# Even-layer prologue: x transposes spread over six PSUM banks, hi/lo splits read straight from PSUM, and row sums of squares taken before the transpose

A Trainium2 kernel in raw Bass, reviewed for correctness before it was run.

## The reference

~~~python
import math
import jax, jax.numpy as jnp
from jax import lax
import numpy as np
D_MODEL = 1024
BATCH = 1
SEQ = 512
DEPTH = 2
EXPAND = 2
D_INNER = EXPAND * D_MODEL
HEAD_DIM = 64
ROPE_THETA = 500000.0
ROPE_DIM = HEAD_DIM // 4
BLOCK = 128
EPS = 1e-6
DA_WIDTH = D_INNER // 2
DA_VDIM = 2 * HEAD_DIM
DA_HEADS = DA_WIDTH // DA_VDIM
HG_WIDTH = D_INNER - DA_WIDTH
HG_EXPAND = 128
HG_HEADS = HG_WIDTH // HG_EXPAND
HG_CHUNK = 64
SW_HEADS = D_INNER // HEAD_DIM
SW_KV_HEADS = SW_HEADS // 8
SW_WINDOW = 128
N_EVEN = (DEPTH + 1) // 2
N_ODD = DEPTH // 2
EVEN_SIZES = (DA_WIDTH, DA_WIDTH, DA_WIDTH, DA_WIDTH,
              HG_WIDTH, HG_WIDTH, HG_WIDTH, HG_WIDTH, HG_WIDTH)
ODD_SIZES = (D_INNER, SW_KV_HEADS * HEAD_DIM, SW_KV_HEADS * HEAD_DIM, D_INNER)
EVEN_IN = sum(EVEN_SIZES)
ODD_IN = sum(ODD_SIZES)
kernel_name = "hybrid_diffattn_hgrn2_swa_encoder"
def rmsnorm(x, w):
    xf = x.astype(jnp.float32)
    y = xf * lax.rsqrt(jnp.mean(xf * xf, axis=-1, keepdims=True) + EPS)
    return (y * w.astype(jnp.float32)).astype(x.dtype)
def split_cols(t, sizes):
    idx = [int(v) for v in np.cumsum(sizes)[:-1]]
    return jnp.split(t, idx, axis=-1)
def rope_tables(seq):
    inv = ROPE_THETA ** (-jnp.arange(0, ROPE_DIM, 2, dtype=jnp.float32) / ROPE_DIM)
    ang = jnp.arange(seq, dtype=jnp.float32)[:, None] * inv[None, :]
    return jnp.cos(ang), jnp.sin(ang)
def partial_rope(x, cos, sin):
    c = cos[None, :, None, :].astype(x.dtype)
    s = sin[None, :, None, :].astype(x.dtype)
    x1 = x[..., :ROPE_DIM // 2]
    x2 = x[..., ROPE_DIM // 2:ROPE_DIM]
    return jnp.concatenate([x1 * c - x2 * s, x2 * c + x1 * s, x[..., ROPE_DIM:]], axis=-1)
def differential_attention(q, k, v, lam_p, lam_init, subln_w, cos, sin):
    B, S, _ = q.shape
    H = DA_HEADS
    n = S // BLOCK
    q = partial_rope(q.reshape(B, S, 2 * H, HEAD_DIM), cos, sin).reshape(B, S, H, 2, HEAD_DIM)
    k = partial_rope(k.reshape(B, S, 2 * H, HEAD_DIM), cos, sin).reshape(B, S, H, 2, HEAD_DIM)
    v = v.reshape(B, S, H, DA_VDIM)
    lp = lam_p.astype(jnp.float32)
    lam = jnp.exp(jnp.sum(lp[0] * lp[1])) - jnp.exp(jnp.sum(lp[2] * lp[3])) + lam_init
    scale = HEAD_DIM ** -0.5
    qb = q.reshape(B, n, BLOCK, H, 2, HEAD_DIM).transpose(1, 0, 2, 3, 4, 5)
    def one_block(qx):
        s = jnp.einsum('bqhcd,bkhcd->bhcqk', qx, k, preferred_element_type=jnp.float32) * scale
        p = jax.nn.softmax(s, axis=-1)
        a = p[:, :, 0] - lam * p[:, :, 1]
        return jnp.einsum('bhqk,bkhv->bqhv', a.astype(v.dtype), v)
    o = lax.map(one_block, qb).transpose(1, 0, 2, 3, 4).reshape(B, S, H, DA_VDIM)
    o = rmsnorm(o, subln_w) * (1.0 - lam_init)
    return o.reshape(B, S, DA_WIDTH)
def hgrn2_chunk_scan(q, log_f, k, v):
    B, S, H, dk = q.shape
    dv = v.shape[-1]
    C = HG_CHUNK
    n = S // C
    def to_chunks(t):
        return t.reshape(B, n, C, H, t.shape[-1]).transpose(1, 0, 3, 2, 4)
    qc, gc, kc, vc = to_chunks(q), to_chunks(log_f), to_chunks(k), to_chunks(v)
    G = jnp.cumsum(gc, axis=3)
    tril = jnp.tril(jnp.ones((C, C), dtype=bool))[None, None, :, :, None]
    def step(state, xs):
        qb, Gb, kb, vb = xs
        diff = Gb[:, :, :, None, :] - Gb[:, :, None, :, :]
        decay = jnp.exp(jnp.where(tril, diff, -jnp.inf))
        A = jnp.einsum('bhtd,bhsd,bhtsd->bhts', qb, kb, decay)
        o = jnp.einsum('bhts,bhsv->bhtv', A, vb)
        o = o + jnp.einsum('bhtd,bhdv->bhtv', qb * jnp.exp(Gb), state)
        g_last = Gb[:, :, -1]
        k_dec = kb * jnp.exp(g_last[:, :, None, :] - Gb)
        new_state = jnp.exp(g_last)[..., None] * state + jnp.einsum('bhsd,bhsv->bhdv', k_dec, vb)
        return new_state, o
    s0 = jnp.zeros((B, H, dk, dv), jnp.float32)
    _, o = lax.scan(step, s0, (qc, G, kc, vc))
    return o.transpose(1, 0, 3, 2, 4).reshape(B, S, H, dv)
def hgrn2_bidirectional(q, f_fwd, f_bwd, i, lb, norm_w):
    B, S, _ = q.shape
    shp = (B, S, HG_HEADS, HG_EXPAND)
    qf = jax.nn.silu(q.astype(jnp.float32)).reshape(shp)
    vf = i.astype(jnp.float32).reshape(shp)
    def gates(z, lb_d):
        z = z.astype(jnp.float32).reshape(shp)
        lb_d = lb_d.reshape(HG_HEADS, HG_EXPAND)
        log_f = jnp.logaddexp(jnp.log(lb_d), jnp.log1p(-lb_d) + jax.nn.log_sigmoid(z))
        key = (1.0 - lb_d) * jax.nn.sigmoid(-z)
        return log_f, key
    lf_f, k_f = gates(f_fwd, lb[0])
    o_f = hgrn2_chunk_scan(qf, lf_f, k_f, vf)
    lf_b, k_b = gates(f_bwd, lb[1])
    rev = lambda t: jnp.flip(t, axis=1)
    o_b = rev(hgrn2_chunk_scan(rev(qf), rev(lf_b), rev(k_b), rev(vf)))
    o = rmsnorm(o_f + o_b, norm_w)
    return o.reshape(B, S, HG_WIDTH).astype(q.dtype)
def window_gqa_with_sink(q, k, v, sink, cos, sin):
    B, S, _ = q.shape
    Hkv = SW_KV_HEADS
    G = SW_HEADS // Hkv
    n = S // BLOCK
    q = partial_rope(q.reshape(B, S, SW_HEADS, HEAD_DIM), cos, sin)
    k = partial_rope(k.reshape(B, S, Hkv, HEAD_DIM), cos, sin)
    v = v.reshape(B, S, Hkv, HEAD_DIM)
    def banded(t):
        tp = jnp.pad(t, ((0, 0), (BLOCK, BLOCK), (0, 0), (0, 0))).reshape(B, n + 2, BLOCK, Hkv, HEAD_DIM)
        band = jnp.concatenate([tp[:, :-2], tp[:, 1:-1], tp[:, 2:]], axis=2)
        return band.transpose(1, 0, 2, 3, 4)
    qb = q.reshape(B, n, BLOCK, Hkv, G, HEAD_DIM).transpose(1, 0, 2, 3, 4, 5)
    kb, vb = banded(k), banded(v)
    sink_g = sink.astype(jnp.float32).reshape(Hkv, G)[None, :, :, None, None]
    q_idx = jnp.arange(BLOCK)[:, None]
    k_off = jnp.arange(3 * BLOCK)[None, :] - BLOCK
    in_window = jnp.abs(k_off - q_idx) <= SW_WINDOW
    scale = HEAD_DIM ** -0.5
    def one_block(args):
        blk, qx, kx, vx = args
        s = jnp.einsum('bqhgd,bkhd->bhgqk', qx, kx, preferred_element_type=jnp.float32) * scale
        key_pos = blk * BLOCK + k_off
        valid = in_window & (key_pos >= 0) & (key_pos < S)
        s = jnp.where(valid, s, -jnp.inf)
        m = jnp.maximum(jnp.max(s, axis=-1, keepdims=True), sink_g)
        p = jnp.exp(s - m)
        p = p / (jnp.sum(p, axis=-1, keepdims=True) + jnp.exp(sink_g - m))
        return jnp.einsum('bhgqk,bkhd->bqhgd', p.astype(vx.dtype), vx)
    o = lax.map(one_block, (jnp.arange(n), qb, kb, vb))
    return o.transpose(1, 0, 2, 3, 4, 5).reshape(B, S, SW_HEADS * HEAD_DIM)
def even_layer(x, norm_w, w_in, w_out, lam_p, lam_init, subln_w, hg_norm_w, lb, cos, sin):
    h = rmsnorm(x, norm_w)
    proj = jnp.einsum('bsd,de->bse', h, w_in)
    qa, ka, va, ga, qh, ffw, fbw, ih, gh = split_cols(proj, EVEN_SIZES)
    oa = differential_attention(qa, ka, va, lam_p, lam_init, subln_w, cos, sin) * jax.nn.silu(ga)
    ob = hgrn2_bidirectional(qh, ffw, fbw, ih, lb, hg_norm_w) * jax.nn.silu(gh)
    return jnp.einsum('bse,ed->bsd', jnp.concatenate([oa, ob], axis=-1), w_out)
def odd_layer(x, norm_w, w_in, w_out, sink, cos, sin):
    h = rmsnorm(x, norm_w)
    proj = jnp.einsum('bsd,de->bse', h, w_in)
    qc, kc, vc, gc = split_cols(proj, ODD_SIZES)
    oc = window_gqa_with_sink(qc, kc, vc, sink, cos, sin) * jax.nn.silu(gc)
    return jnp.einsum('bse,ed->bsd', oc, w_out)
def setup_inputs(seed: int = 0) -> dict:
    key = jax.random.key(seed)
    ks = jax.random.split(key, 16)
    f32 = jnp.float32
    nrm = lambda k, shp, sc: jax.random.normal(k, shp, f32) * sc
    return {
        "x": nrm(ks[0], (BATCH, SEQ, D_MODEL), 1.0),
        "norm_even": 1.0 + nrm(ks[1], (N_EVEN, D_MODEL), 0.02),
        "w_in_even": nrm(ks[2], (N_EVEN, D_MODEL, EVEN_IN), D_MODEL ** -0.5),
        "lambda_qk": nrm(ks[3], (N_EVEN, 4, HEAD_DIM), 0.1),
        "subln_w": 1.0 + nrm(ks[4], (N_EVEN, DA_VDIM), 0.02),
        "hgrn_norm_w": 1.0 + nrm(ks[5], (N_EVEN, HG_EXPAND), 0.02),
        "hgrn_lb_logits": nrm(ks[6], (2, N_EVEN, HG_WIDTH), 0.5),
        "w_out_even": nrm(ks[7], (N_EVEN, D_INNER, D_MODEL), D_INNER ** -0.5),
        "norm_odd": 1.0 + nrm(ks[8], (N_ODD, D_MODEL), 0.02),
        "w_in_odd": nrm(ks[9], (N_ODD, D_MODEL, ODD_IN), D_MODEL ** -0.5),
        "sink_logits": nrm(ks[10], (N_ODD, SW_HEADS), 0.5),
        "w_out_odd": nrm(ks[11], (N_ODD, D_INNER, D_MODEL), D_INNER ** -0.5),
        "final_norm": 1.0 + nrm(ks[12], (D_MODEL,), 0.02),
    }
def reference(x, norm_even, w_in_even, lambda_qk, subln_w, hgrn_norm_w, hgrn_lb_logits,
              w_out_even, norm_odd, w_in_odd, sink_logits, w_out_odd, final_norm):
    S = x.shape[1]
    cos, sin = rope_tables(S)
    lb_cum = jnp.cumsum(jax.nn.softmax(hgrn_lb_logits.astype(jnp.float32), axis=1), axis=1)
    lb_all = lb_cum - lb_cum[:, :1]
    for layer in range(DEPTH):
        j = layer // 2
        if layer % 2 == 0:
            lam_init = 0.8 - 0.6 * math.exp(-0.3 * layer)
            x = x + even_layer(x, norm_even[j], w_in_even[j], w_out_even[j], lambda_qk[j],
                               lam_init, subln_w[j], hgrn_norm_w[j], lb_all[:, j], cos, sin)
        else:
            x = x + odd_layer(x, norm_odd[j], w_in_odd[j], w_out_odd[j], sink_logits[j], cos, sin)
    return rmsnorm(x, final_norm)
_drawn_inputs = setup_inputs
def setup_inputs(seed=0):
    import zlib
    import numpy as np
    out = dict(_drawn_inputs(seed))
    spreads = {}
    factors = {'norm_even': 3.165,
     'lambda_qk': 8.0,
     'subln_w': 8.0,
     'hgrn_norm_w': 6.455,
     'norm_odd': 8.0,
     'sink_logits': 8.0,
     'final_norm': 2.893}
    for name, (base, spread) in spreads.items():
        noise = np.random.default_rng([zlib.crc32(name.encode()), seed]).standard_normal(out[name].shape)
        drawn = base * np.exp(spread * noise) if base else spread * noise
        out[name] = __import__('jax').numpy.asarray(drawn.astype(out[name].dtype))
    for name, factor in factors.items():
        out[name] = (out[name] * factor).astype(out[name].dtype)
    return out
~~~

## The kernel before

This version passed the check below.

Parts that the change does not touch are left out, as marked.

~~~python
from contextlib import ExitStack
import numpy as np
import concourse.bass as bass
from concourse import mybir
ALU = mybir.AluOpType
ACT = mybir.ActivationFunctionType
AX_X = mybir.AxisListType.X
F32 = mybir.dt.float32
F32R = mybir.dt.float32r
BF16 = mybir.dt.bfloat16
U8 = mybir.dt.uint8
P = 128
SEQ = 512
DM = 1024
KT = DM // P
DI = 2 * DM
HD = 64
ROPE = HD // 4
NC = SEQ // P
HEADS = 8
PAIRS = 16
LEVELS = 7
ORDER = (6, 5, 0, 1, 2, 3, 4)
LP = P + 1
ODD_FIRST = (DI, DI + 2 * P, 0)
SCALE = HD ** -0.5
LAM_INIT = 0.8 - 0.6 * 1.0
EPS = 1e-6
MASKED = -1e30
EXP_LOG = "natural_log_exp_and_others"
DMA = 16
SWAP = list(range(ROPE // 2, ROPE)) + list(range(ROPE // 2)) + list(range(ROPE, 32))
class Count:
# ... lines 34 to 37 left out
    def due(self, h, n):
        return not isinstance(self.at(h, n), int) or self.at(h, n) > 0
def chunked(ap, width=P):
    return ap.rearrange("p (c w) -> p c w", w=width)
class Bank:
    def __init__(self, nc, ctx, name, per=0, lead=0, tensor=None):
        self.t = ctx.enter_context(nc.psum_tensor(f"bank_{name}", [P, SEQ], F32)) if tensor is None else tensor
        self.full = Count(ctx.enter_context(nc.semaphore(f"{name}_full")), per, lead)
        self.free = Count(ctx.enter_context(nc.semaphore(f"{name}_free")), per, lead)
# ... lines 47 to 52 left out
class Root:
    def __init__(self, nc, ctx, name, xT, ones, eps, squares, rstd):
        sem = lambda s: Count(ctx.enter_context(nc.semaphore(f"{name}_{s}")))
        self.squared, self.added, self.summed = map(sem, ("squared", "added", "summed"))
        self.logged, self.rooted = map(sem, ("logged", "rooted"))
        self.xT, self.ones, self.eps, self.squares, self.rstd = xT, ones, eps, squares, rstd
    def square(self, act, k):
        slots = len(self.squares)
        if k >= slots:
            act.wait_ge(self.added.sem, self.added.at(0, max(1, k - slots)))
        act.activation(self.squares[k % slots], self.xT[:, k], ACT.Square).then_inc(self.squared.sem, 1)
    def add(self, dve, k):
        dve.wait_ge(self.squared.sem, self.squared.at(0, k + 1))
        if k == 1:
            dve.tensor_tensor(self.rstd, self.squares[0], self.squares[1], ALU.add).then_inc(self.added.sem, 1)
        else:
            dve.wait_ge(self.added.sem, self.added.at(0, k - 1))
            dve.tensor_tensor(self.rstd, self.rstd, self.squares[k % len(self.squares)],
                              ALU.add).then_inc(self.added.sem, 1)
    def sum(self, pe, bank):
        pe.wait_ge(self.added.sem, self.added.at(0, KT - 1))
        pe.matmul(bank[:], self.ones, self.rstd, start=True, stop=True).then_inc(self.summed.sem, 1)
    def root(self, act, bank):
        act.wait_ge(self.summed.sem, self.summed.at(0, 1))
        act.activation(self.rstd, bank[:], ACT.Ln, bias=self.eps, scale=1.0 / DM).then_inc(self.logged.sem, 1)
        act.wait_ge(self.logged.sem, self.logged.at(0, 1))
        act.activation(self.rstd, self.rstd, ACT.Exp, scale=-0.5).then_inc(self.rooted.sem, 1)
class Unscaled:
    def __init__(self, nc, ctx, name, xT, w, hH, hL):
        sem = lambda s: Count(ctx.enter_context(nc.semaphore(f"{name}_{s}")))
        self.high, self.low = map(sem, ("high", "low"))
        self.xT, self.w, self.hH, self.hL = xT, w, hH, hL
    def split_high(self, act, k):
        act.activation(self.hH[:, k], self.xT[:, k], ACT.Copy, scale=self.w[:, k:k + 1]).then_inc(self.high.sem, 1)
    def split_low(self, dve, k):
        dve.wait_ge(self.high.sem, self.high.at(0, k + 1))
        dve.scalar_tensor_tensor(out=self.hL[:, k], in0=self.xT[:, k], scalar=self.w[:, k:k + 1],
                                 in1=self.hH[:, k].bitcast(F32), op0=ALU.mult,
                                 op1=ALU.subtract).then_inc(self.low.sem, 1)
class Handover:
    def __init__(self, nc, ctx, xT, wn, ones, eps, rstd):
        self.hH = ctx.enter_context(nc.sbuf_tensor("hH", [P, KT, SEQ], F32R))
        self.hL = ctx.enter_context(nc.sbuf_tensor("hL", [P, KT, SEQ], F32R))
        tensors = [ctx.enter_context(nc.psum_tensor(f"bank_proj{b}", [P, SEQ], F32)) for b in range(2)]
        self.tensors = tensors
        self.PB = [Bank(nc, ctx, "odd_proj0", 6, 2, tensors[0]), Bank(nc, ctx, "odd_proj1", 2, 3, tensors[1])]
        self.raw = Unscaled(nc, ctx, "unscaled", xT, wn[:, 1], self.hH, self.hL)
        self.rms = Root(nc, ctx, "rms_next", xT, ones, eps, None, rstd)
        self.w_landed = [Count(ctx.enter_context(nc.semaphore(f"odd_weights{i}_landed")), 1,
                               (1, 1, 2, 1)[i], DMA) for i in range(4)]
        self.rope_landed = Count(ctx.enter_context(nc.semaphore("rope_again_landed")), unit=DMA)
        self.third_high, self.third_low = (Count(ctx.enter_context(nc.semaphore(f"third_weights_{part}")))
                                           for part in ("high", "low"))
    def project(self, pe, w_hi, w_lo, bank, tiles):
        for k in tiles:
            pe.wait_ge(self.raw.low.sem, self.raw.low.at(0, k + 1))
            mm = split_product(pe, bank[:], w_hi[:, k], w_lo[:, k], self.hH[:, k], self.hL[:, k], k == 0, k == KT - 1)
            if k == KT - 1:
                mm.then_inc(bank.full.sem, 1)
def even_layer(nc, w_raw, w_hi, w_lo, wn, rstd, xT, eye, ones, rope, eps, x, w_in, w_out, norm, lam, subln, hgw,
               rope_d, levels_d, eye_d, w_in_next, norm_next, over):
    with ExitStack() as ctx:
        sb = lambda name, shape, dt=F32: ctx.enter_context(nc.sbuf_tensor(name, shape, dt))
        sem = lambda name, *a, **k: Count(ctx.enter_context(nc.semaphore(name)), *a, **k)
# ... lines 117 to 141 left out
        sq, yn = turned[:, 0], sb("yn", [P, SEQ])
        level_mask = sb("level_mask", [P, LEVELS, P], U8)
        w_sub, w_hg = sb("w_sub", [P, 1]), sb("w_hg", [P, 1])
        x_rstd = sb("x_rstd", [P, SEQ])
        ones_r = sb("ones_r", [P, P], F32R)
        row_max, neg_max = small[:, 0:8], small[:, 8:16]
        row_sum, weight = small[:, 16:24], small[:, 24:32]
        lam_t, lam_e = small[:, 32:33], small[:, 34:36]
        total = small[:, 40:48].rearrange("p (d c) -> p d c", d=2)
        att = attT[:, 0:NC * SEQ].rearrange("p (s t) -> p s t", s=NC)
        att_diag = attT[:, :].rearrange("p (c w) -> p c w", w=SEQ + P)[:, :, 0:P]
        key_sum = attT[:, NC * SEQ:2560]
        mask_raw = scaled[:, :, :, :].rearrange("p a b t -> p (a b t)")[:, 0:LEVELS * P].rearrange(
            "p (l t) -> p l t", t=P)
        PB = [Bank(nc, ctx, f"proj{b}", 3, 1, (*over.tensors, None)[b]) for b in range(3)]
        S = [Bank(nc, ctx, "score0", 10, 0), Bank(nc, ctx, "score1", 9, 0)]
        O, W = Bank(nc, ctx, "out", 6, -4), Bank(nc, ctx, "wide", 4, -3)
        T = Bank(nc, ctx, "turn", 8, 0)
        x_landed = [sem(f"x_landed{i}", unit=DMA) for i in range(2)]
        landed = sem("constants_landed", unit=DMA)
        norm_landed, rope_landed = sem("norm_landed", unit=DMA), sem("rope_landed", unit=DMA)
        x_turned, x_kept = sem("x_turned"), [sem(f"x_kept{i}") for i in range(2)]
        x_tiles = [t.rearrange("p (a d) -> p a d", a=2)
                   for t in (mixT[:, :, :].rearrange("p c t -> p (c t)"), attT[:, 0:2 * DM])]
        ready = sem("constants_ready")
        lam_steps = sem("lambda_steps")
        w_in_sem = [sem(f"weights{i}_landed", 3, 1, unit=DMA) for i in range(3)]
        w_high, w_low = sem("weights_high", 9, 3), sem("weights_low", 9, 3)
# ... lines 170 to 197 left out
        SECTION = {1: 5, 2: 6, 3: 7, 4: 4, 5: 8, 6: 3, 7: 0, 8: 1, 9: 2}
# ... lines 199 to 217 left out
        LATE = {4: (PB[0], 3), 5: (PB[1], 3), 6: (PB[2], 3), 7: (W, 3)}
        LAST = {0: (S[0], 1), 1: (S[1], 1), 2: (PB[2], 4), 3: (T, 1), 4: (W, 0), 5: (O, 0), 6: (S[0], 2), 7: (S[1], 2)}
# ... lines 220 to 227 left out
        last_hi = ks[:, :, :, :].rearrange("p c i t -> p (c i t)").rearrange("p (m d) -> p m d", m=2)
        last_lo = [tile[:, :, :].rearrange("p i t -> p (i t)") for tile in (qs, parts)]
        last_y = hL[:, KT - 2:KT]
        o_last = mixT[:, :, :].rearrange("p c t -> p (c t)")[:, 0:DM]
        block = ctx.enter_context(nc.Block())
        @block.sync
        def _(sp):
            sp.dma_start(eye[:], eye_d).then_inc(x_landed[0].sem, DMA)
            sp.dma_start(wn[:, 0], norm).then_inc(norm_landed.sem, DMA)
            for i in range(2):
                for a in range(2):
                    part = x[2 * a * P:2 * (a + 1) * P, i * SEQ:(i + 1) * SEQ].rearrange("(t p) d -> p t d", p=P)
                    sp.dma_start(x_tiles[a][:, :, i * SEQ:(i + 1) * SEQ], part).then_inc(x_landed[i].sem, DMA)
            def load(h, n):
                if w_low.due(h, n - 3):
                    sp.wait_ge(w_low.sem, w_low.at(h, n - 3))
                sp.sem_inc(load_go.sem, 1)
                head = h + 1 if n > 6 else h
                col = SECTION[(n - 1) % 9 + 1] * DM + head * P
# ... lines 247 to 272 left out
                    for part in range(2):
                        sp.dma_start(qs[HD * part:HD * part + HD, c, :].bitcast(F32),
                                     parts[HD * c:HD * c + HD, part, :].bitcast(F32)).then_inc(q_moved.sem, DMA)
            def move_k(h):
                sp.wait_ge(roped.sem, roped.at(h, 10))
                for c in range(2):
                    for twice in range(2):
                        sp.dma_start(ks[HD * twice:HD * twice + HD, c, :, :].bitcast(F32),
                                     parts[HD * c:HD * c + HD, :, :].bitcast(F32)).then_inc(k_moved.sem, DMA)
            load(0, -2)
            load(0, -1)
            sp.dma_start(rope[:], rope_d).then_inc(rope_landed.sem, DMA)
            load(0, 0)
            for to, of in ((wn[:, 1], norm_next), (w_sub[:], subln), (w_hg[:], hgw), (mask_raw, levels_d)):
                sp.dma_start(to, of).then_inc(landed.sem, DMA)
            sp.dma_start(yn[:, 0:4 * HD], lam.broadcast_to([P, 4 * HD])).then_inc(landed.sem, DMA)
            for n in (1, 2, 3):
                load(0, n)
            move_q(-1)
            load(0, 4)
# ... lines 293 to 318 left out
            sp.wait_ge(over.third_low.sem, over.third_low.at(0, 1))
            sp.dma_start(w_raw[2][:], w_next[:, :, KT * P:(KT + 1) * P]).then_inc(over.w_landed[2].sem, DMA)
        @block.tensor
        def _(pe):
            pe.sem_inc(O.full.sem, 1)
            pe.sem_inc(W.full.sem, 1)
            for k in range(KT):
                if k % 4 == 0:
                    pe.wait_ge(x_landed[k // 4].sem, x_landed[k // 4].at(0, 2 if k else 3))
                if k >= 2:
                    pe.wait_ge(x_kept[k % 2].sem, x_kept[k % 2].at(0, k // 2))
                for t in range(NC):
                    mm = pe.transpose(S[k % 2][:, t * P:(t + 1) * P], x_tiles[t // 2][:, t % 2, k * P:(k + 1) * P],
                                      eye[:])
                mm.then_inc(x_turned.sem, 1)
            pe.wait_ge(ready.sem, ready.at(0, 5))
            def proj(h, n, first=0, end=KT):
                bank, use = bank_of(n)
                if first == 0:
                    pe.wait_ge(w_low.sem, w_low.at(h, n))
                    if bank.free.due(h, use - 1):
                        pe.wait_ge(bank.free.sem, bank.free.at(h, use - 1))
                s = (n + 2) % 3
                for k in range(first, end):
                    if n == -2:
                        pe.wait_ge(raw.low.sem, raw.low.at(0, k + 1))
                    mm = split_product(pe, bank[:], w_hi[s][:, k], w_lo[s][:, k], hH[:, k], hL[:, k],
                                       k == 0, k == KT - 1)
                if end == KT:
                    mm.then_inc(bank.full.sem, 1)
            def turn(h, use, of):
                if T.free.due(h, use - 1):
                    pe.wait_ge(T.free.sem, T.free.at(h, use - 1))
# ... lines 352 to 380 left out
            def sum_last_squares(h, use, n):
                pe.wait_ge(T.free.sem, T.free.at(h, use - 1))
                pe.wait_ge(squared.sem, squared.at(HEADS - 1, 5 - n))
                pe.matmul(T[:], ones, sq, start=True, stop=True).then_inc(T.full.sem, 1)
            def out_tiles(h, js):
# ... lines 386 to 442 left out
                                   scaled[:, i % 2, 1, c * P:(c + 1) * P], start=True, stop=True)
                mm.then_inc(S[i % 2].full.sem, 1)
            def recurrence_values(h):
                pe.wait_ge(S[0].free.sem, S[0].free.at(h, 0))
                pe.wait_ge(S[1].free.sem, S[1].free.at(h, 0))
                pe.wait_ge(far_kept.sem, far_kept.at(h, 0))
                pe.wait_ge(T.free.sem, T.free.at(h, -6))
                values(h, 1, vh, att)
            proj(0, -2)
            proj(0, -1, 0, 5)
            rms.sum(pe, T)
            proj(0, -1, 5)
            proj(0, 0)
            proj(0, 1, 0, 2)
            pe.wait_ge(PB[2].free.sem, PB[2].free.at(0, 0))
            turn(0, 1, vt)
            proj(0, 1, 2)
            def iteration(h, first, last):
                proj(h, 2)
                if not first:
                    recurrence_values(h)
                scores(h, 0)
                proj(h, 3)
                if not first:
                    sum_squares(h, 1, 1)
                scores(h, 1)
# ... lines 469 to 549 left out
            close_tile(7)
            for k in range(1, KT - 1):
                project_odd(k)
            pe.wait_ge(T.free.sem, T.free.at(HEADS, 1))
            rms_next.sum(pe, T)
            project_odd(KT - 1)
        @block.scalar
        def _(act):
            act.preload_act_table_set(EXP_LOG)
            def keep_x(k):
                act.wait_ge(x_turned.sem, x_turned.at(0, k + 1))
                act.activation(xT[:, k], S[0][:], ACT.Copy).then_inc(x_kept[0].sem, 1)
            def high_x(k):
                act.wait_ge(x_kept[k % 2].sem, x_kept[k % 2].at(0, k // 2 + 1))
                raw.split_high(act, k)
            def high(h, n):
                s = (n + 2) % 3
                act.wait_ge(w_in_sem[s].sem, w_in_sem[s].at(h, (n + 2) // 3))
                bank, use = bank_of(n - 3)
                if bank.full.due(h, use):
                    act.wait_ge(bank.full.sem, bank.full.at(h, use))
                act.activation(w_hi[s][:], w_raw[s][:], ACT.Copy).then_inc(w_high.sem, 1)
            def high_out(h, m):
                act.wait_ge(o_in.sem, o_in.at(h, m + 1))
# ... lines 574 to 577 left out
                act.activation((last_hi if final(h) else o_hi)[:, m], o_last if final(h) and m else o_raw[:],
                               ACT.Copy).then_inc(o_high.sem, 1)
            def high_third():
                act.wait_ge(over.w_landed[2].sem, over.w_landed[2].at(0, -1))
                act.wait_ge(PB[2].full.sem, PB[2].full.at(HEADS - 1, 2))
                act.activation(w_hi[2][:], w_raw[2][:], ACT.Copy).then_inc(over.third_high.sem, 1)
            def soften(h, d):
                bank = PB[d]
# ... lines 586 to 590 left out
                act.wait_ge(softplus.sem, softplus.at(h, 3 * d + 1))
                act.activation(at, at, ACT.Exp, scale=-1.0).then_inc(softplus.sem, 1)
                act.wait_ge(softplus.sem, softplus.at(h, 3 * d + 2))
                act.activation(at, at, ACT.Ln, bias=1.0).then_inc(softplus.sem, 1)
            def square(h, use, n):
                act.wait_ge(O.full.sem, O.full.at(h, o_use(h, use)))
                act.wait_ge(T.full.sem, T.full.at(h, 7 - 8 if n == 1 else 1))
                if squared.due(h, 2 * n - 2):
                    act.wait_ge(squared.sem, squared.at(h, 2 * n - 2))
                act.activation(sq, O[:], ACT.Square).then_inc(squared.sem, 1)
                act.wait_ge(q_moved.sem, q_moved.at(h, 0))
                act.wait_ge(k_moved.sem, k_moved.at(h, 0))
                act.activation(parts[:, 0], O[:], ACT.Square).then_inc(squared.sem, 1)
            def last_square(h, use, n):
                act.wait_ge(O.full.sem, O.full.at(h, o_use(h, use)))
                act.wait_ge(T.full.sem, T.full.at(h, 7 - 8 if n == 1 else 1))
                act.wait_ge(squared.sem, squared.at(HEADS - 1, 4 - n))
                act.activation(sq, O[:], ACT.Square).then_inc(squared.sem, 1)
            def root(h, use, n):
                act.wait_ge(T.full.sem, T.full.at(h, use))
                if (y_da if n == 1 else y_hg).due(h, 0 if n == 1 else 1):
                    act.wait_ge((y_da if n == 1 else y_hg).sem, (y_da if n == 1 else y_hg).at(h, 0 if n == 1 else 1))
                act.activation(rstd[:], T[:], ACT.Ln, bias=eps, scale=1.0 / P).then_inc(T.free.sem, 1)
                act.wait_ge(T.free.sem, T.free.at(h, use))
                act.activation(rstd[:], rstd[:], ACT.Exp, scale=-0.5).then_inc(rooted.sem, 1)
            def key(h, d):
                act.wait_ge(log_key.sem, log_key.at(h, d + 1))
                act.activation(soft[:, d], keys[:, d], ACT.Exp).then_inc(key_exp.sem, 1)
            def soft_max(h, t):
                act.wait_ge(neg_peak.sem, neg_peak.at(h, t + 1))
                if mixing.due(h, 4 * t):
                    act.wait_ge(mixing.sem, mixing.at(h, 4 * t))
                for c in range(2):
                    i = 2 * t + c
                    act.activation(probs[:, c], S[c][:], ACT.Exp, bias=neg_max[:, i:i + 1], scale=SCALE,
                                   accum_out=row_sum[:, i:i + 1]).then_inc(S[c].free.sem, 1)
            def weigh_second(h, t):
                act.wait_ge(mixing.sem, mixing.at(h, 4 * t + 2))
                act.activation(probs[:, 1], probs[:, 1], ACT.Copy,
                               scale=weight[:, 2 * t + 1:2 * t + 2]).then_inc(mixing.sem, 1)
            def keep_values(h, use, into, out_use):
                act.wait_ge(T.full.sem, T.full.at(h, use))
                if O.full.due(h, out_use):
                    act.wait_ge(O.full.sem, O.full.at(h, out_use))
                act.activation(into[:, :, :].rearrange("p c f -> p (c f)"), T[:], ACT.Copy).then_inc(T.free.sem, 1)
            def keep_mix(h, t):
                act.wait_ge(T.full.sem, T.full.at(h, 3 + t))
                if O.full.due(h, 0):
                    act.wait_ge(O.full.sem, O.full.at(h, 0))
                act.activation(mixT[:, :, t * P:(t + 1) * P], chunked(T[:]), ACT.Copy).then_inc(T.free.sem, 1)
            def silu(h, n, into):
                bank, use = bank_of(n)
                act.wait_ge(bank.free.sem, bank.free.at(h, use))
                act.activation(into[:], into[:], ACT.Silu).then_inc(opened.sem, 1)
            def far_decays(h):
                act.wait_ge(summed.sem, summed.at(h, 2 * NC))
                if far_scaled.due(h, 0):
                    act.wait_ge(far_scaled.sem, far_scaled.at(h, 0))
                act.activation(total[:, 0], gf[:, :, P], ACT.Exp).then_inc(far_exp.sem, 1)
                act.activation(total[:, 1], gb[:, :, P], ACT.Exp).then_inc(far_exp.sem, 1)
                act.wait_ge(key_both.sem, key_both.at(h, 1))
                act.activation(chunked(soft[:, 0, 0:3 * P]), gf[:, 1:NC, 1:LP], ACT.Exp).then_inc(far_exp.sem, 1)
                act.wait_ge(far_diff.sem, far_diff.at(h, 2))
                act.activation(decay[:, 1, 0:3 * P], decay[:, 1, 0:3 * P], ACT.Exp).then_inc(far_exp.sem, 1)
                if S[0].full.due(h, 0):
                    act.wait_ge(S[0].full.sem, S[0].full.at(h, 0))
                act.activation(scaled[:, 0, 1, 0:3 * P], decay[:, 0, 0:3 * P], ACT.Exp).then_inc(far_exp.sem, 1)
                act.wait_ge(shifted.sem, shifted.at(h, 2))
                act.activation(scaled[:, 1, 1, 0:3 * P], keys[:, 1, P:4 * P], ACT.Exp).then_inc(far_exp.sem, 1)
            def keep_far(h, x):
# ... lines 661 to 668 left out
                for (s, t0, t1, col), count in ((one, far_kept), (two, bank.free)):
                    act.activation(att[:, s, t0 * P:t1 * P], bank[:, col * P:(col + t1 - t0) * P],
                                   ACT.Copy).then_inc(count.sem, 1)
            def near_decays(h, i):
                act.wait_ge(near_diff.sem, near_diff.at(h, 4 * (i + 1)))
# ... lines 674 to 680 left out
                act.wait_ge(bank.full.sem, bank.full.at(h, 7))
                if i == 0:
                    act.wait_ge(S[0].free.sem, S[0].free.at(h, 5))
                for s in range(0, P, b):
                    t = s ^ b
                    place = act.activation(att_diag[s:s + b, :, t:t + b], chunked(bank[:])[s:s + b, :, t:t + b], ACT.Copy)
                    if s + b == P:
                        place.then_inc(bank.free.sem, 1)
            act.wait_ge(norm_landed.sem, norm_landed.at(0, 1))
            keep_x(0)
            high_x(0)
            high_x(1)
            keep_x(2)
            high_x(2)
            high_x(3)
            keep_x(4)
            high(0, -2)
            high_x(4)
            high_x(5)
            keep_x(6)
            high_x(6)
            high_x(7)
            high(0, -1)
            for k in range(KT):
                rms.square(act, k)
            high(0, 0)
            high(0, 1)
            rms.root(act, T)
            act.wait_ge(lam_steps.sem, lam_steps.at(0, 2))
            act.activation(lam_e, lam_e, ACT.Exp).then_inc(lam_steps.sem, 1)
            high(0, 2)
            act.wait_ge(T.full.sem, T.full.at(0, 1))
            act.activation(v[:, :, :].rearrange("p c f -> p (c f)"), T[:], ACT.Copy).then_inc(T.free.sem, 1)
            def iteration(h, first, last):
                high(h, 3)
                soften(h, 0)
                high(h, 4)
# ... lines 718 to 818 left out
        def _(dve):
            dve.sem_inc(O.free.sem, 1)
            dve.sem_inc(W.free.sem, 1)
            for at, value in ((ones, 1.0), (eps, EPS), (gf[:, :, 0:1], 0.0), (gb[:, :, 0:1], 0.0)):
                dve.memset(at, value).then_inc(ready.sem, 1)
            dve.wait_ge(ready.sem, ready.at(0, 1))
            dve.tensor_copy(ones_r[:], ones).then_inc(ready.sem, 1)
            def keep_x(k):
                dve.wait_ge(x_turned.sem, x_turned.at(0, k + 1))
                dve.tensor_copy(xT[:, k], S[1][:]).then_inc(x_kept[1].sem, 1)
            def scale(h, n, into):
                bank, use = bank_of(n)
                dve.wait_ge(bank.full.sem, bank.full.at(h, use))
                dve.tensor_tensor(into, bank[:], x_rstd[:], ALU.mult).then_inc(bank.free.sem, 1)
            def scale_vt(h, n, turned_use):
                if T.full.due(h, turned_use):
                    dve.wait_ge(T.full.sem, T.full.at(h, turned_use))
                scale(h, n, vt[:])
            def scale_rope():
                dve.wait_ge(rope_landed.sem, rope_landed.at(0, 1))
                dve.wait_ge(rms.rooted.sem, rms.rooted.at(0, 1))
                for i in range(2):
                    dve.tensor_tensor(rope[:, i], rope[:, i], x_rstd[:], ALU.mult).then_inc(rope_scaled.sem, 1)
                dve.wait_ge(rope_scaled.sem, rope_scaled.at(0, 2))
            def first_lambda():
# ... lines 844 to 847 left out
                dve.wait_ge(lam_steps.sem, lam_steps.at(0, 1))
                dve.tensor_reduce(lam_e, prod, AX_X, ALU.add).then_inc(lam_steps.sem, 1)
            def last_lambda():
                dve.tensor_copy(level_mask[:], mask_raw).then_inc(ready.sem, 1)
                dve.wait_ge(lam_steps.sem, lam_steps.at(0, 3))
                dve.tensor_tensor(lam_t, lam_e[:, 0:1], lam_e[:, 1:2], ALU.subtract).then_inc(lam_steps.sem, 1)
                dve.wait_ge(lam_steps.sem, lam_steps.at(0, 4))
                dve.tensor_scalar(lam_t, lam_t, LAM_INIT, None, ALU.add).then_inc(lam_steps.sem, 1)
                dve.wait_ge(lam_steps.sem, lam_steps.at(0, 5))
                dve.wait_ge(ready.sem, ready.at(0, 6))
            def gates(h, d):
                g = (gf, gb)[d]
                dve.wait_ge(softplus.sem, softplus.at(h, 3 * d + 3))
                if summed.due(h, NC * d):
                    dve.wait_ge(summed.sem, summed.at(h, NC * d))
                dve.scalar_tensor_tensor(out=lf[:], in0=keys[:, d], scalar=0.0, in1=soft[:, d], op0=ALU.min,
                                         op1=ALU.subtract).then_inc(log_f.sem, 1)
                dve.wait_ge(log_f.sem, log_f.at(h, d + 1))
                dve.tensor_tensor(keys[:, d], lf[:], keys[:, d], ALU.subtract).then_inc(log_key.sem, 1)
                for c in range(NC):
                    dve.tensor_tensor_scan(g[:, c, 1:LP], ones, lf[:, c * P:(c + 1) * P], 0.0, ALU.mult,
                                           ALU.add).then_inc(summed.sem, 1)
            def maxima(h, t):
                if neg_peak.due(h, t):
# ... lines 872 to 879 left out
            def square_lows(h, n):
                dve.wait_ge(squared.sem, squared.at(h, 2 * n))
                dve.tensor_tensor(parts[:, 1], sq, parts[:, 0].bitcast(F32), ALU.subtract).then_inc(square_low.sem, 1)
            def weigh(h, t):
# ... lines 884 to 891 left out
            def mixes(h, t):
# ... lines 893 to 896 left out
                dve.scalar_tensor_tensor(out=mix[:], in0=probs[:, 0], scalar=weight[:, 2 * t:2 * t + 1],
                                         in1=probs[:, 1], op0=ALU.mult, op1=ALU.subtract).then_inc(mixing.sem, 1)
            def add_out(h, js):
                for j in js:
# ... lines 901 to 903 left out
                    dve.wait_ge(bank.free.sem, bank.free.at(at, use - 1))
                    dve.tensor_tensor(xT[:, j], xT[:, j], bank[:], ALU.add).then_inc(bank.free.sem, 1)
            def normalize(h, m):
                n, w = (1, w_hg) if m else (2, w_sub)
# ... lines 908 to 929 left out
            def rotate(h, n):
# ... lines 931 to 937 left out
                dve.wait_ge(bank.free.sem, bank.free.at(h, use))
                dve.tensor_tensor(turned[:, 1], turned[:, 1], rope[:, 1], ALU.mult).then_inc(roped.sem, 1)
                dve.wait_ge(roped.sem, roped.at(h, i + 2))
                dve.tensor_tensor(turned[:, 0], turned[:, 0], turned[:, 1], ALU.add).then_inc(roped.sem, 1)
                dve.wait_ge(roped.sem, roped.at(h, i + 3))
                moved, count = (k_moved, 0) if n == 7 else (q_moved, 4)
                if moved.due(h, count):
                    dve.wait_ge(moved.sem, moved.at(h, count))
                dve.tensor_copy(parts[:, 0], turned[:, 0]).then_inc(roped.sem, 1)
                dve.wait_ge(roped.sem, roped.at(h, i + 4))
                dve.tensor_tensor(parts[:, 1], turned[:, 0], parts[:, 0].bitcast(F32),
                                  ALU.subtract).then_inc(roped.sem, 1)
            def shift_keys(h):
                dve.wait_ge(key_exp.sem, key_exp.at(h, 2))
                dve.wait_ge(summed.sem, summed.at(h, 2 * NC))
                dve.tensor_tensor(chunked(keys[:, 0]), chunked(keys[:, 0]), gf[:, :, 1:LP],
                                  ALU.subtract).then_inc(shifted.sem, 1)
                dve.tensor_tensor(chunked(keys[:, 1]), chunked(keys[:, 1]), gb[:, :, 0:P],
                                  ALU.add).then_inc(shifted.sem, 1)
            def far_differences(h):
                if near_exp.due(h, 0):
# ... lines 959 to 963 left out
                dve.tensor_tensor(chunked(decay[:, 0, 0:3 * P]), edge(gf), chunked(keys[:, 0, 0:3 * P]),
                                  ALU.add).then_inc(far_diff.sem, 1)
            def both_keys(h):
                dve.wait_ge(key_exp.sem, key_exp.at(h, 2))
                if S[0].full.due(h, -5):
                    dve.wait_ge(S[0].full.sem, S[0].full.at(h, -5))
                dve.tensor_tensor(key_sum, soft[:, 0], soft[:, 1], ALU.add).then_inc(key_both.sem, 1)
            def place_diagonal(h):
                dve.wait_ge(S[0].full.sem, S[0].full.at(h, 5))
# ... lines 973 to 976 left out
            def far_scale(h):
# ... lines 978 to 980 left out
                dve.wait_ge(opened.sem, opened.at(h, 1))
                mul = lambda out, a, b: dve.tensor_tensor(out, a, b, ALU.mult).then_inc(far_scaled.sem, 1)
                by = lambda out, a, s: dve.tensor_scalar(out, a, s, None, ALU.mult).then_inc(far_scaled.sem, 1)
                mul(qf[:, 0:2 * P], query[:, P:3 * P], from_f[:, 0:2 * P])
                mul(qf[:, 3 * P:4 * P], query[:, 3 * P:4 * P], from_f[:, 2 * P:3 * P])
# ... lines 986 to 992 left out
            def near_differences(h, i):
# ... lines 994 to 1002 left out
                mid_f, mid_b = middle(gf, l), middle(gb, l)
                dve.tensor_tensor(key_left, mid_f, key_f, ALU.add).then_inc(near_diff.sem, 1)
                dve.tensor_tensor(key_right, key_b, mid_b, ALU.subtract).then_inc(near_diff.sem, 1)
                dve.tensor_tensor(query_left, mid_b, query_b, ALU.subtract).then_inc(near_diff.sem, 1)
# ... lines 1007 to 1025 left out
            def place_level(h, i):
                bank = S[i % 2]
                dve.wait_ge(bank.full.sem, bank.full.at(h, 7 + i // 2))
                if i == 2:
                    dve.wait_ge(S[0].free.sem, S[0].free.at(h, 7))
                dve.wait_ge(S[(i - 1) % 2].free.sem, S[(i - 1) % 2].free.at(h, 7 + (i - 1) // 2))
                dve.sem_inc(place_go.sem, 1)
                dve.copy_predicated(att_diag, level_mask[:, ORDER[i]].unsqueeze(1).broadcast_to([P, NC, P]),
                                    chunked(bank[:])).then_inc(bank.free.sem, 1)
            dve.wait_ge(norm_landed.sem, norm_landed.at(0, 1))
            keep_x(1)
            raw.split_low(dve, 0)
            raw.split_low(dve, 1)
            keep_x(3)
            raw.split_low(dve, 2)
            keep_x(5)
            raw.split_low(dve, 3)
            low(0, -2)
            raw.split_low(dve, 4)
            keep_x(7)
            for k in range(5, KT):
                raw.split_low(dve, k)
            low(0, -1)
            for k in range(1, KT):
                rms.add(dve, k)
            low(0, 0)
            low(0, 1)
            first_lambda()
            scale_rope()
            rotate(-1, 7)
            scale_vt(0, 0, 0)
            rotate(-1, 8)
            low(0, 2)
            last_lambda()
            scale(0, 1, keys[:, 0])
            def iteration(h, first, last):
                low(h, 3)
                gates(h, 0)
                scale(h, 2, keys[:, 1])
                low(h, 4)
                if first:
                    maxima(h, 0)
# ... lines 1068 to 1197 left out
def odd_layer(nc, w_raw, w_hi, w_lo, rstd, xT, eye, rope, eps, w_in, w_out, norm_out, sink_d, band_d, out, over):
    with ExitStack() as ctx:
        sb = lambda name, shape, dt=F32: ctx.enter_context(nc.sbuf_tensor(name, shape, dt))
        sem = lambda name, *a, **k: Count(ctx.enter_context(nc.semaphore(name)), *a, **k)
        SLOTS = 4
# ... lines 1203 to 1231 left out
        PB = over.PB
        S = [Bank(nc, ctx, f"odd_score{a}", 8) for a in range(2)]
        T = [Bank(nc, ctx, f"odd_turn{a}", 8, a) for a in range(2)]
        O, W = Bank(nc, ctx, "odd_out", 4), Bank(nc, ctx, "odd_wide", 6, -5)
# ... lines 1236 to 1261 left out
        ROWS = {(0, 0): (S[0], 10), (1, 0): (S[1], 10), (0, 1): (W, 10), (1, 1): (O, 5),
                (2, 0): (T[0], 10), (3, 0): (PB[0], 7), (2, 1): (T[1], 10), (3, 1): (PB[1], 4)}
        ADDED = {(0, 0): ((O, 4), (S[0], 9)), (0, 1): ((S[1], 9), (W, 9)),
                 (1, 0): ((PB[0], 6), (T[0], 9)), (1, 1): ((T[1], 9), (PB[1], 3))}
        TWO = {(0, 0): (O, 4), (0, 2): (S[0], 9), (0, 4): (S[1], 9), (0, 6): (W, 9),
# ... lines 1267 to 1789 left out
        def _(dve):
# ... lines 1791 to 1806 left out
            ROTATED = {-5: -15, -3: -10, -1: -5, 0: 0, 1: 0, 3: 5}
# ... lines 1808 to 2106 left out
def hybrid_encoder(nc, x, norm_even, w_in_even, lambda_qk, subln_w, hgrn_norm_w, w_out_even, norm_odd, w_in_odd,
                   sink_logits, w_out_odd, final_norm, rope_d, levels_d, eye_d, band_d, out):
    with ExitStack() as ctx:
        sb = lambda name, shape, dt=F32: ctx.enter_context(nc.sbuf_tensor(name, shape, dt))
# ... lines 2111 to 2140 left out
def kernel(x, norm_even, w_in_even, lambda_qk, subln_w, hgrn_norm_w, hgrn_lb_logits, w_out_even, norm_odd, w_in_odd,
# ... lines 2142 to 2158 left out
    for name, a in arrays.items():
        feeds[f"in_{name}"] = a = np.ascontiguousarray(a)
        args.append(nc.dram_tensor(f"in_{name}", a.shape, mybir.dt.from_np(a.dtype), kind="ExternalInput").ap())
    args.append(nc.dram_tensor("out", (SEQ, DM), F32, kind="ExternalOutput").ap())
# ... lines 2163 to 2165 left out
~~~

## The change

The change shortens the start of the even layer. The eight transposed x tiles go to six PSUM banks that are still idle, so the tensor engine waits for a bank only at tiles 6 and 7, and `hH`/`hL` are computed directly from PSUM while the copies into `xT` move off the critical path. The mean square no longer needs eight squares, seven adds and a ones-matmul. ScalarE squares the untransposed rows with `accum_out`, VectorE broadcasts the four sums, and four transposes replicate them over all partitions in bank T. Loads, weight splits and the lambda steps are reordered to match.

~~~diff
--- before.py
+++ after.py
@@ -81,13 +81,15 @@
     def __init__(self, nc, ctx, name, xT, w, hH, hL):
         sem = lambda s: Count(ctx.enter_context(nc.semaphore(f"{name}_{s}")))
         self.high, self.low = map(sem, ("high", "low"))
         self.xT, self.w, self.hH, self.hL = xT, w, hH, hL
-    def split_high(self, act, k):
-        act.activation(self.hH[:, k], self.xT[:, k], ACT.Copy, scale=self.w[:, k:k + 1]).then_inc(self.high.sem, 1)
-    def split_low(self, dve, k):
+    def split_high(self, act, k, of=None):
+        of = self.xT[:, k] if of is None else of
+        act.activation(self.hH[:, k], of, ACT.Copy, scale=self.w[:, k:k + 1]).then_inc(self.high.sem, 1)
+    def split_low(self, dve, k, of=None):
+        of = self.xT[:, k] if of is None else of
         dve.wait_ge(self.high.sem, self.high.at(0, k + 1))
-        dve.scalar_tensor_tensor(out=self.hL[:, k], in0=self.xT[:, k], scalar=self.w[:, k:k + 1],
+        dve.scalar_tensor_tensor(out=self.hL[:, k], in0=of, scalar=self.w[:, k:k + 1],
                                  in1=self.hH[:, k].bitcast(F32), op0=ALU.mult,
                                  op1=ALU.subtract).then_inc(self.low.sem, 1)
 class Handover:
     def __init__(self, nc, ctx, xT, wn, ones, eps, rstd):
@@ -147,8 +149,9 @@
         row_max, neg_max = small[:, 0:8], small[:, 8:16]
         row_sum, weight = small[:, 16:24], small[:, 24:32]
         lam_t, lam_e = small[:, 32:33], small[:, 34:36]
         total = small[:, 40:48].rearrange("p (d c) -> p d c", d=2)
+        x_squares = small[:, 48:48 + NC]
         att = attT[:, 0:NC * SEQ].rearrange("p (s t) -> p s t", s=NC)
         att_diag = attT[:, :].rearrange("p (c w) -> p c w", w=SEQ + P)[:, :, 0:P]
         key_sum = attT[:, NC * SEQ:2560]
         mask_raw = scaled[:, :, :, :].rearrange("p a b t -> p (a b t)")[:, 0:LEVELS * P].rearrange(
@@ -156,8 +159,10 @@
         PB = [Bank(nc, ctx, f"proj{b}", 3, 1, (*over.tensors, None)[b]) for b in range(3)]
         S = [Bank(nc, ctx, "score0", 10, 0), Bank(nc, ctx, "score1", 9, 0)]
         O, W = Bank(nc, ctx, "out", 6, -4), Bank(nc, ctx, "wide", 4, -3)
         T = Bank(nc, ctx, "turn", 8, 0)
+        XB = [S[0], S[1], T, O, W, PB[2], S[0], S[1]]
+        KEPT = (1, 2, 5, 3, 4, 6, 7)
         x_landed = [sem(f"x_landed{i}", unit=DMA) for i in range(2)]
         landed = sem("constants_landed", unit=DMA)
         norm_landed, rope_landed = sem("norm_landed", unit=DMA), sem("rope_landed", unit=DMA)
         x_turned, x_kept = sem("x_turned"), [sem(f"x_kept{i}") for i in range(2)]
@@ -233,9 +238,9 @@
         @block.sync
         def _(sp):
             sp.dma_start(eye[:], eye_d).then_inc(x_landed[0].sem, DMA)
             sp.dma_start(wn[:, 0], norm).then_inc(norm_landed.sem, DMA)
-            for i in range(2):
+            def load_x(i):
                 for a in range(2):
                     part = x[2 * a * P:2 * (a + 1) * P, i * SEQ:(i + 1) * SEQ].rearrange("(t p) d -> p t d", p=P)
                     sp.dma_start(x_tiles[a][:, :, i * SEQ:(i + 1) * SEQ], part).then_inc(x_landed[i].sem, DMA)
             def load(h, n):
@@ -278,9 +283,11 @@
                 for c in range(2):
                     for twice in range(2):
                         sp.dma_start(ks[HD * twice:HD * twice + HD, c, :, :].bitcast(F32),
                                      parts[HD * c:HD * c + HD, :, :].bitcast(F32)).then_inc(k_moved.sem, DMA)
+            load_x(0)
             load(0, -2)
+            load_x(1)
             load(0, -1)
             sp.dma_start(rope[:], rope_d).then_inc(rope_landed.sem, DMA)
             load(0, 0)
             for to, of in ((wn[:, 1], norm_next), (w_sub[:], subln), (w_hg[:], hgw), (mask_raw, levels_d)):
@@ -324,12 +331,14 @@
             pe.sem_inc(W.full.sem, 1)
             for k in range(KT):
                 if k % 4 == 0:
                     pe.wait_ge(x_landed[k // 4].sem, x_landed[k // 4].at(0, 2 if k else 3))
-                if k >= 2:
-                    pe.wait_ge(x_kept[k % 2].sem, x_kept[k % 2].at(0, k // 2))
+                if k == 6:
+                    pe.wait_ge(raw.low.sem, raw.low.at(0, 1))
+                if k >= 6:
+                    pe.wait_ge(x_kept[k % 2].sem, x_kept[k % 2].at(0, 1))
                 for t in range(NC):
-                    mm = pe.transpose(S[k % 2][:, t * P:(t + 1) * P], x_tiles[t // 2][:, t % 2, k * P:(k + 1) * P],
+                    mm = pe.transpose(XB[k][:, t * P:(t + 1) * P], x_tiles[t // 2][:, t % 2, k * P:(k + 1) * P],
                                       eye[:])
                 mm.then_inc(x_turned.sem, 1)
             pe.wait_ge(ready.sem, ready.at(0, 5))
             def proj(h, n, first=0, end=KT):
@@ -448,16 +457,21 @@
                 pe.wait_ge(far_kept.sem, far_kept.at(h, 0))
                 pe.wait_ge(T.free.sem, T.free.at(h, -6))
                 values(h, 1, vh, att)
             proj(0, -2)
-            proj(0, -1, 0, 5)
-            rms.sum(pe, T)
-            proj(0, -1, 5)
+            proj(0, -1, 0, 6)
+            pe.wait_ge(rms.added.sem, rms.added.at(0, 1))
+            pe.wait_ge(x_kept[1].sem, x_kept[1].at(0, 2))
+            for t in range(NC):
+                mm = pe.transpose(T[:, t * P:(t + 1) * P], x_rstd[:, t * P:(t + 1) * P], eye[:])
+            mm.then_inc(rms.summed.sem, 1)
+            proj(0, -1, 6)
+            pe.wait_ge(x_kept[1].sem, x_kept[1].at(0, 3))
             proj(0, 0)
-            proj(0, 1, 0, 2)
+            proj(0, 1, 0, 5)
             pe.wait_ge(PB[2].free.sem, PB[2].free.at(0, 0))
             turn(0, 1, vt)
-            proj(0, 1, 2)
+            proj(0, 1, 5)
             def iteration(h, first, last):
                 proj(h, 2)
                 if not first:
                     recurrence_values(h)
@@ -555,14 +569,14 @@
             project_odd(KT - 1)
         @block.scalar
         def _(act):
             act.preload_act_table_set(EXP_LOG)
-            def keep_x(k):
+            def keep_first_x():
+                act.wait_ge(x_turned.sem, x_turned.at(0, 1))
+                act.activation(xT[:, 0], XB[0][:], ACT.Copy).then_inc(x_kept[0].sem, 1)
+            def high_x(k):
                 act.wait_ge(x_turned.sem, x_turned.at(0, k + 1))
-                act.activation(xT[:, k], S[0][:], ACT.Copy).then_inc(x_kept[0].sem, 1)
-            def high_x(k):
-                act.wait_ge(x_kept[k % 2].sem, x_kept[k % 2].at(0, k // 2 + 1))
-                raw.split_high(act, k)
+                raw.split_high(act, k, XB[k][:])
             def high(h, n):
                 s = (n + 2) % 3
                 act.wait_ge(w_in_sem[s].sem, w_in_sem[s].at(h, (n + 2) // 3))
                 bank, use = bank_of(n - 3)
@@ -686,27 +700,23 @@
                     place = act.activation(att_diag[s:s + b, :, t:t + b], chunked(bank[:])[s:s + b, :, t:t + b], ACT.Copy)
                     if s + b == P:
                         place.then_inc(bank.free.sem, 1)
             act.wait_ge(norm_landed.sem, norm_landed.at(0, 1))
-            keep_x(0)
             high_x(0)
+            high(0, -2)
             high_x(1)
-            keep_x(2)
-            high_x(2)
-            high_x(3)
-            keep_x(4)
-            high(0, -2)
-            high_x(4)
-            high_x(5)
-            keep_x(6)
-            high_x(6)
-            high_x(7)
+            keep_first_x()
+            for k in range(2, KT):
+                high_x(k)
             high(0, -1)
-            for k in range(KT):
-                rms.square(act, k)
+            for t, into in enumerate((decay, soft, turned, probs)):
+                for i in range(2):
+                    act.wait_ge(x_landed[i].sem, x_landed[i].at(0, 2 if i else 3))
+                act.activation(into[:, :, :].rearrange("p a t -> p (a t)"), x_tiles[t // 2][:, t % 2, :], ACT.Square,
+                               accum_out=x_squares[:, t:t + 1]).then_inc(rms.squared.sem, 1)
             high(0, 0)
+            rms.root(act, T)
             high(0, 1)
-            rms.root(act, T)
             act.wait_ge(lam_steps.sem, lam_steps.at(0, 2))
             act.activation(lam_e, lam_e, ACT.Exp).then_inc(lam_steps.sem, 1)
             high(0, 2)
             act.wait_ge(T.full.sem, T.full.at(0, 1))
@@ -824,9 +834,9 @@
             dve.wait_ge(ready.sem, ready.at(0, 1))
             dve.tensor_copy(ones_r[:], ones).then_inc(ready.sem, 1)
             def keep_x(k):
                 dve.wait_ge(x_turned.sem, x_turned.at(0, k + 1))
-                dve.tensor_copy(xT[:, k], S[1][:]).then_inc(x_kept[1].sem, 1)
+                dve.tensor_copy(xT[:, k], XB[k][:]).then_inc(x_kept[1].sem, 1)
             def scale(h, n, into):
                 bank, use = bank_of(n)
                 dve.wait_ge(bank.full.sem, bank.full.at(h, use))
                 dve.tensor_tensor(into, bank[:], x_rstd[:], ALU.mult).then_inc(bank.free.sem, 1)
@@ -1032,31 +1042,29 @@
                 dve.sem_inc(place_go.sem, 1)
                 dve.copy_predicated(att_diag, level_mask[:, ORDER[i]].unsqueeze(1).broadcast_to([P, NC, P]),
                                     chunked(bank[:])).then_inc(bank.free.sem, 1)
             dve.wait_ge(norm_landed.sem, norm_landed.at(0, 1))
-            keep_x(1)
-            raw.split_low(dve, 0)
-            raw.split_low(dve, 1)
-            keep_x(3)
-            raw.split_low(dve, 2)
-            keep_x(5)
-            raw.split_low(dve, 3)
+            low_x = lambda k: raw.split_low(dve, k, XB[k][:])
+            low_x(0)
             low(0, -2)
-            raw.split_low(dve, 4)
-            keep_x(7)
-            for k in range(5, KT):
-                raw.split_low(dve, k)
+            low_x(1)
+            keep_x(KEPT[0])
+            for k in range(2, KT):
+                low_x(k)
             low(0, -1)
-            for k in range(1, KT):
-                rms.add(dve, k)
+            for k in KEPT[1:6]:
+                keep_x(k)
+            dve.wait_ge(rms.squared.sem, rms.squared.at(0, NC))
+            dve.tensor_copy(chunked(x_rstd[:]), x_squares.unsqueeze(2).broadcast_to([P, NC, P])).then_inc(rms.added.sem, 1)
+            keep_x(KEPT[6])
             low(0, 0)
+            scale_rope()
             low(0, 1)
+            rotate(-1, 7)
             first_lambda()
-            scale_rope()
-            rotate(-1, 7)
+            low(0, 2)
             scale_vt(0, 0, 0)
             rotate(-1, 8)
-            low(0, 2)
             last_lambda()
             scale(0, 1, keys[:, 0])
             def iteration(h, first, last):
                 low(h, 3)
~~~

## The check

The check is the build for the chip, then a run in the instruction-level simulator with its race detector on. The run must end, and the outputs must be finite and agree with the reference within bounds. The ways it can end:

A. it passes
B. a data race: two accesses to the same memory (SBUF, PSUM or DRAM) that nothing orders, a PSUM bank conflict among them
C. a semaphore race: a wait that different increments can meet, or an increment or clear that is not ordered with a wait and can change what the wait sees
D. deadlock or hang: instructions wait on each other for ever, whether the build finds the cycle, the simulator stops, or the run times out
E. NaN or inf turns up in an output or on the way
F. wrong values: finite, but they differ from the reference by more than the check allows
G. a read of memory that was never written or still holds another tile's data, or an access out of bounds
H. the build refuses the kernel: no space, an operand or instruction that the hardware rules do not allow, or a check of the builder such as low-precision accumulation
I. the chip stops the program with an error

## The review, before the run

**Bank reuse inside the transpose loop.** `XB` repeats only S[0] (k=0, 6) and S[1] (k=1, 7).
- S[0] has three readers for k=0: `high_x(0)`, `low_x(0)` and `keep_first_x`. Before k=6 PE waits `raw.low` ≥ 1, which implies high(0), and `x_kept[0]` ≥ 1. All three are covered.
- S[1] is read by `high_x(1)`, `low_x(1)` and `keep_x(1)`. PE waits `x_kept[1]` ≥ 1. VectorE runs `low_x(1)` before `keep_x(1)`, and `low_x(1)` waited for high ≥ 2. Covered.

**Banks handed to their normal owners.** `KEPT = (1, 2, 5, 3, 4, 6, 7)` makes `x_kept[1]` mean: 2 = T drained, 3 = PB[2] drained, 4 = O, 5 = W, 6 = S[0], 7 = S[1].
- The transposes into T wait for ≥ 2 and for `rms.added` ≥ 1.
- `proj(0, 0)` writes PB[2] and waits for ≥ 3.
- Scores, O and W come after `w_low` waits on `low(0, 0)` and later, which VectorE issues after `keep_x(7)`.
- `turn(0, 1, vt)` overwrites T after `PB[2].free`. VectorE raises that after `scale_rope` waited for `rms.rooted`, so ScalarE's Ln read of T is finished.

**Least trusted place.** `keep_first_x` on ScalarE and `low_x(0)` on VectorE both read S[0]. `keep_first_x` waits only for `x_turned` ≥ 1, so nothing orders the two reads.
- For every other tile the second and third reads are both on VectorE.
- No data is at stake because neither access writes. The Trainium skill's PSUM page does count simultaneous reads by two engines in one bank as a collision.
- In time, `low_x(0)` starts as soon as `high_x(0)` ends. ScalarE must first wait for weights, run `high(0, -2)` over 1024 columns and then `high_x(1)`. An actual overlap is unlikely, but a detector that goes by ordering and counts read against read would report it.

**Sum of squares.** `x_squares[p, t]` is the sum over all 1024 features of token t·128+p. The broadcast puts it in `x_rstd[p, t*P + j]`, and each block's transpose gives `T[j, t*P + p]`. That is the same replicated layout the ones-matmul gave, and `root` still applies 1/DM. PE's read of `x_rstd` is ordered before the Ln write by `rms.summed`.

**Scratch and lifetimes.** The squares land in `decay, soft, turned, probs`. VectorE waits `rms.squared` ≥ 4 before any later user can run, so reuse is ordered. `x_tiles` (in `mixT` and `attT`) now live until the squares, and the first overwrites come well after that wait. The width of `small` past column 48 and the absence of aliasing between `probs` and `scaled` (which holds `mask_raw`) sit in lines not shown. Those are the remaining build or race risks.

**Counts.** `x_kept[0]` gets 1 increment, `x_kept[1]` 7, `squared` 4, `added` 1 and `summed` 1. Each wait names a reachable value and each semaphore has one producer. ScalarE's `x_landed` waits use 3 and 2 transfers, the same as PE's.

**Deadlock.**
- `low(0, 2)` now precedes `scale_vt`. It needs `high(0, 2)`, which needs `lam_steps` ≥ 2 (`first_lambda`, earlier on VectorE), `PB[1].full` (`proj(0, -1)`) and `load(0, 2)` (needs `low(0, -1)`).
- `proj(0, -1, 6)` waits behind the T transposes, which need only earlier VectorE work.
- `rms.root` ahead of `high(0, 1)` needs nothing from `high(0, 1)`.
- `rotate(-1, 8)` needs `move_q(-1)`, which follows `load(0, 3)`, which needs `low(0, 0)`.
- No cycle found.

**Operands and numerics.** `scalar_tensor_tensor` has one PSUM tensor input. The splits read the same fp32 values that `xT` used to hold. `accum_out` is already used without clearing in `soft_max`. `keep_x` and `keep_first_x` fill all eight `xT` tiles.

Chances: A 0.64, B 0.22, C 0.02, D 0.03, E 0.01, F 0.03, G 0.02, H 0.03, I 0.00.

Forecast: A

## The result

The version failed with a data race.

~~~text
PsumBankConflict: PSUM bank conflict (core 0): Activation READ(bank_score0) and the earlier DVE READ(bank_score0) both use PSUM bank 3, partitions 0-31, and nothing orders them: the earlier instruction is DVE instruction #6 and engine Activation is only synchronized with DVE instructions through #0. Two engines may not access one 2048-byte PSUM bank within the same 32-partition quadrant at the same time, reads included and whether or not their bytes overlap (here partitions 0-127 on DVE and 0-127 on Activation): the bank is one single-ported RAM per partition and the hardware does not arbitrate. On trn2 the NEFF runs to completion and NRT reports TRAINIUM_NC_ERROR_TYPE_PSUM_COLLISION (NRT_EXEC_COMPLETED_WITH_ERR, code 1004), a colliding read can return corrupted data and a colliding Activation or DVE write is mostly dropped; measured for every pairing of a PE write, an Activation read or write and a DVE read or write in one block, clean across quadrants and across banks. Order the two with a semaphore wait, or put them on different banks. (neuron-cc's scheduler fences such pairs, in a pass concourse does not run; Tile serializes the accesses to each PSUM bank.)
Prior Instruction I-2663 : DVE TensorScalarPtr wait:S[unscaled_even_high]>=1 out=[dt.float32r@hL_set:[[4096, 128], [1, 512]]] in=[dt.float32@bank_score0_set:[[512, 128], [1, 512]], dt.float32@wn_set:[[16, 128], [1, 1]], dt.float32@hH_set:[[4096, 128], [1, 512]]] op0=AluOpType.mult reverse0=False op1=AluOpType.subtract reverse1=False apply_transpose=False is_tensor_scalar_addr=False is_scalar_tensor_tensor=True is_tensor_tensor_scan=False negate_second_output=False  update:S[unscaled_even_low]++1
Current Instruction I-1935 : ACT Activation wait:S[x_turned]>=1 out=[dt.float32@xT_set:[[4096, 128], [1, 512]]] in=[dt.float32@bank_score0_set:[[512, 128], [1, 512]], 0, 1, 0] func=ActivationFunctionType.Copy  update:S[x_kept0]++1
~~~

## The repair

A later version passed the same check. Against the failing version:

~~~diff
--- before.py
+++ after.py
@@ -566,18 +566,19 @@
                 project_odd(k)
             pe.wait_ge(T.free.sem, T.free.at(HEADS, 1))
             rms_next.sum(pe, T)
             project_odd(KT - 1)
         @block.scalar
         def _(act):
             act.preload_act_table_set(EXP_LOG)
             def keep_first_x():
                 act.wait_ge(x_turned.sem, x_turned.at(0, 1))
+                act.wait_ge(raw.low.sem, raw.low.at(0, 1))
                 act.activation(xT[:, 0], XB[0][:], ACT.Copy).then_inc(x_kept[0].sem, 1)
             def high_x(k):
                 act.wait_ge(x_turned.sem, x_turned.at(0, k + 1))
                 raw.split_high(act, k, XB[k][:])
             def high(h, n):
                 s = (n + 2) % 3
                 act.wait_ge(w_in_sem[s].sem, w_in_sem[s].at(h, (n + 2) // 3))
                 bank, use = bank_of(n - 3)
                 if bank.full.due(h, use):
~~~

## Why

**The lines.** Tile 0 of x is transposed into S[0], since `XB = [S[0], S[1], T, O, W, PB[2], S[0], S[1]]`. Three instructions on two engines then read that bank directly.
- ScalarE runs `high_x(0)`.
- VectorE runs `low_x(0)`, which is `raw.split_low(dve, k, XB[k][:])`.
- ScalarE runs `keep_first_x()`, which copies S[0] into `xT[:, 0]`.

The first two are ordered by `dve.wait_ge(self.high.sem, self.high.at(0, k + 1))`. The third waits only for `act.wait_ge(x_turned.sem, x_turned.at(0, 1))`, which says that PE has finished writing. It says nothing about VectorE.

**How the message follows.** The prior instruction waits `S[unscaled_even_high]>=1`. The wait value is k + 1, so this is `split_low` with k = 0. The current instruction raises `x_kept0`, and `keep_first_x` is the only one in this version that does.

Before `keep_first_x`, ScalarE issues `high_x(0)`, `high(0, -2)` and `high_x(1)`. Its waits are on `norm_landed`, `x_turned` at 1 and 2, and `w_in_sem`. The helper `high` can also wait for a bank filled by PE. No VectorE increment is among them. The PE transposes behind `x_turned` 1 and 2 do not wait for VectorE either, because PE's `raw.low` wait stands at `k == 6`. This agrees with "only synchronized with DVE instructions through #0".

Counting VectorE compute instructions gives four memsets, the copy into `ones_r`, then `low_x(0)` as the sixth. That fits "#6" if waits and `sem_inc` are not counted.

**What the change disturbed.** Earlier, ScalarE alone drained S[0] in this prologue and VectorE alone drained S[1]. The splits read `xT` in SBUF, where a ScalarE read and a VectorE read need no order. Moving the splits to PSUM put readers from both engines on one bank. For tiles 1 to 7 the order holds: ScalarE reads first, VectorE's split waits for it, and the copy to `xT` follows on VectorE. Tile 0 alone returns to ScalarE for a third read.

PE's waits before reusing S[0] at k = 6 protect all the readers from the next write. They do not order the readers among themselves.

**The repair.** It is one line in `keep_first_x`: `act.wait_ge(raw.low.sem, raw.low.at(0, 1))`. VectorE issues its splits in order, and `low_x(0)` is the first to raise that semaphore. The increment is attached to the reading instruction itself, so the wait passes only once that read is complete.

The two reads can then never overlap, so this cures the fault and does not merely silence the check. It adds no cycle: `low_x(0)` needs `high_x(0)`, which comes earlier on ScalarE than the new wait.

The repair touches nothing else, and the repaired version passed. The sums by `accum_out`, the transposes of `x_rstd` into T, the `KEPT` order and the reordered loads therefore have nothing to do with the failure.

**Not settled.** The message proves missing order, not overlap in time. Nothing shown says how close in time the two reads came.

## On a chip

It could do harm if the two reads overlap in time. The Trainium skill's PSUM page says that a ScalarE read and a VectorE read of one bank and quadrant raise a collision, that the run then ends with status 1004, and that colliding readers mostly get wrong data. No chip run is shown, and the weight conversion and `high_x(1)` placed between the two reads on ScalarE may often keep them apart.

## The review in hindsight

The review found the exact pair under "Least trusted place": `keep_first_x` and `low_x(0)` on S[0], with "nothing orders the two reads". It gave B 0.22 and forecast A, so it named the cause and chose another letter.

The wrong step was to weigh timing: "An actual overlap is unlikely, but a detector that goes by ordering and counts read against read would report it." The check is described as having a race detector and counts a PSUM bank conflict as a data race, which is a matter of order. Once every ScalarE wait before `keep_first_x` had been seen to lack a VectorE semaphore, the outcome was nearly decided.

"No data is at stake because neither access writes" is also false for PSUM. The page that the review cites says that colliding reads return wrong data.

The first section's "All three are covered" was right about PE's next write, but did not bear on the readers among themselves. The judgments on sums, counts and deadlock held, since the repaired version passed with that code unchanged.

## What to carry to other kernels

When a change makes an operand come from PSUM instead of an SBUF copy, list every reader of that bank by engine and find a semaphore between each pair on different engines, reads against reads included. Waiting for the PE write, and making PE wait before it writes again, does not order the readers among themselves. Likely timing does not close such a gap: the detector here reported a pair that nothing ordered. If the first engine comes back to the bank after the second, it needs a wait, direct or through another engine, that cannot pass before the second engine's read is complete.
